# A change to a kernel

A Trainium2 kernel in Tile for eight cores. Each change is traced through the code before it is run; then its result is given, and at the end why.

## The inputs

From the reference program:

~~~python
D_MODEL = 2048
BATCH = 1
SEQ = 512
DEPTH = 1
CHUNK = 64
Q_BLOCK = 128
EPS = 1e-6
ROPE_THETA = 10000.0
M_HEADS = 4
M_DV = D_MODEL // 2 // M_HEADS
M_DQK = M_DV // 2
M_CONV = 4
GATE_CAP = 15.0
M_WIDTH = M_HEADS * M_DV
A_HEADS = 8
A_DH = D_MODEL // 2 // A_HEADS // 2
A_DV = 2 * A_DH
A_WIDTH = A_HEADS * A_DV
D_FF = -(-8 * D_MODEL // (3 * 256)) * 256
N_MQK = M_HEADS * M_DQK
IN_SIZES = (N_MQK, N_MQK, M_WIDTH, M_WIDTH, M_HEADS, M_HEADS,
            2 * A_HEADS * A_DH, 2 * A_HEADS * A_DH, A_WIDTH)
N_IN = sum(IN_SIZES)
kernel_name = "hybrid_mlstm_diffattn_block"
_drawn_inputs = setup_float32
def setup_float32(seed: int = 0) -> dict:
    key = jax.random.key(0)
    ks = jax.random.split(key, 20)
    f32 = jnp.float32
    def nrm(k, shape, s):
        return s * jax.random.normal(k, shape, f32)
    return {
        "x": nrm(ks[0], (BATCH, SEQ, D_MODEL), 1.0),
        "norm1_g": 1.0 + nrm(ks[1], (DEPTH, D_MODEL), 0.02),
        "w_in": nrm(ks[2], (DEPTH, D_MODEL, N_IN), D_MODEL ** -0.5),
        "conv_w": nrm(ks[3], (DEPTH, M_CONV, 2 * N_MQK), M_CONV ** -0.5),
        "conv_b": nrm(ks[4], (DEPTH, 2 * N_MQK), 0.02),
        "b_igate": nrm(ks[5], (DEPTH, M_HEADS), 0.1),
        "b_fgate": jnp.linspace(3.0, 6.0, M_HEADS, dtype=f32)[None, :] + nrm(ks[6], (DEPTH, M_HEADS), 0.1),
        "mnorm_g": 1.0 + nrm(ks[7], (DEPTH, M_HEADS, M_DV), 0.02),
        "lambda_q1": nrm(ks[8], (DEPTH, A_DH), 0.1),
        "lambda_k1": nrm(ks[9], (DEPTH, A_DH), 0.1),
        "lambda_q2": nrm(ks[10], (DEPTH, A_DH), 0.1),
        "lambda_k2": nrm(ks[11], (DEPTH, A_DH), 0.1),
        "subln_g": 1.0 + nrm(ks[12], (DEPTH, A_DV), 0.02),
        "w_out": nrm(ks[13], (DEPTH, M_WIDTH + A_WIDTH, D_MODEL), (M_WIDTH + A_WIDTH) ** -0.5),
        "norm2_g": 1.0 + nrm(ks[14], (DEPTH, D_MODEL), 0.02),
        "w_gate": nrm(ks[15], (DEPTH, D_MODEL, D_FF), D_MODEL ** -0.5),
        "w_up": nrm(ks[16], (DEPTH, D_MODEL, D_FF), D_MODEL ** -0.5),
        "w_down": nrm(ks[17], (DEPTH, D_FF, D_MODEL), D_FF ** -0.5),
        "final_g": 1.0 + nrm(ks[18], (D_MODEL,), 0.02),
    }
def setup_float32(seed=0):
    import zlib
    import numpy as np
    out = dict(_drawn_inputs(seed))
    spreads = {}
    factors = {'conv_b': 8.0,
     'b_igate': 64.0,
     'mnorm_g': 89.601,
     'lambda_k1': 8.0,
     'lambda_q2': 8.0,
     'subln_g': 65.441,
     'norm2_g': 12.471,
     'final_g': 22.878}
    for name, (base, spread) in spreads.items():
        noise = np.random.default_rng([zlib.crc32(name.encode()), seed]).standard_normal(out[name].shape)
        drawn = base * np.exp(spread * noise) if base else spread * noise
        out[name] = __import__('jax').numpy.asarray(drawn.astype(out[name].dtype))
    for name, factor in factors.items():
        out[name] = (out[name] * factor).astype(out[name].dtype)
    return out
def setup_inputs():
    return {k: jnp.asarray(v).astype(jnp.bfloat16) for k, v in setup_float32(0).items()}
~~~

## The kernel

This version passes the check below. Parts that the changes do not touch are left out, as marked.

~~~python
import math
import ml_dtypes
import numpy as np
import concourse.bass as bass
from concourse import mybir
ACT = mybir.ActivationFunctionType
ALU = mybir.AluOpType
BF = mybir.dt.bfloat16
F32 = mybir.dt.float32
AX = mybir.AxisListType
EPS = 1e-6
def input_shard_spec():
# ... lines 13 to 54 left out
def kernel(tc, ins, outs):
    nc = tc.nc
    G = [list(range(8))]
    PE, DVE, SC, POOL, SP = nc.tensor, nc.vector, nc.scalar, nc.gpsimd, nc.sync
    x = ins["x"][0]
    w_in = ins["w_in"][0].rearrange("(a p) n -> p a n", p=128)
# ... lines 61 to 63 left out
    cbf_d = nc.inline_tensor(c_rest, name="cbf")
    cf_d = nc.inline_tensor(_const_f32(), name="cf32")
    with tc.sbuf_pool(name="keep", bufs=1) as keep:
        ident_t = keep.tile([128, 128], BF, name="ident")
        cbf = keep.tile([128, 1408], BF, name="cbf_s")
        cf = keep.tile([128, 256], F32, name="cf_s")
        ident = ident_t[:]
        perm = cbf[:, 0:128]
        maskl = cbf[:, 128:256]
        maskr = cbf[:, 256:384]
        cos = cbf[:, 384:896]
        sin = cbf[:, 896:1408]
        identf = cf[:, 0:128]
        maskc = cf[:, 128:256]
        bufA = keep.tile([128, 12288], BF, tag="A", name="bufA")
        bufB = keep.tile([128, 12288], BF, tag="B", name="bufB")
        xT = bufB[:, 0:8192].rearrange("p (k t) -> p k t", k=16)
        wo = keep.tile([128, 16, 256], BF, name="wo")
        wg = keep.tile([128, 16, 768], BF, name="wg")
# ... lines 83 to 89 stand in the diff
        onesb = keep.tile([128, 1], BF, name="onesb")
        mhalf = keep.tile([128, 4], F32, name="mhalf")
        gfb = keep.tile([128, 256], BF, name="gfb")
        vec1 = keep.tile([2, 128], BF, name="vec1")
        vec2 = keep.tile([32, 128], BF, name="vec2")
        v1T = keep.tile([128, 2], F32, name="v1T")
        vT = keep.tile([128, 32], F32, name="vT")
        x1b = keep.tile([128, 2, 512], BF, name="x1b")
        rs2bc = keep.tile([128, 512], F32, name="rs2bc")
        rs2h = keep.tile([128, 256], F32, name="rs2h")
        def rstd_from(ss, n, out_t, width, eps=EPS):
            DVE.tensor_scalar(out_t, ss, 1.0 / n, eps, ALU.mult, ALU.add)
            POOL.tensor_tensor(out_t, out_t, mhalf[:, 0:width], ALU.pow)
        def row_mm(p, nat, t):
            PE.matmul(p[:, t * 128:(t + 1) * 128], lhsT=nat[:, t:t + 1].to_broadcast([128, 128]), rhs=identf, start=True, stop=True)
        def bcast_cols(nat, p, dst):
            for t in range(4):
                row_mm(p, nat, t)
            SC.copy(dst, p[:])
        wgr = ins["w_gate"][0].rearrange("(k p) n -> p k n", p=128)
        wur = ins["w_up"][0].rearrange("(k p) n -> p k n", p=128)
        def gate_load(dst, after=None):
# ... lines 112 to 115 left out
        def load_cols(w, wr, lo, n, src, after=None):
# ... lines 117 to 121 left out
        ):
          qkx_t = bufA[:, 0:4096].rearrange("p (r t) -> p r t", r=8)
          with (
            tc.collective(
                replica_groups=G,
                shared_outs=[xT, ss1g[:], qkx_t, hssg[:], xg[:], ss2g[:]] + [c[:] for c in catm + cata],
                sems=16,
            ) as cc,
            tc.manual_schedule(),
        ):
            s_ss1, s_qk, s_t0, s_t1, *s_rest = cc.sems
            s_h, s_cm, s_ca, s_x, s_s2 = (s_rest[2 * i:2 * i + 2] for i in range(5))
            def acc(shape=(128, 512), dt=F32):
                return ps.tile(list(shape), dt, tag="acc", bufs=6, name="acc")
            def tp(shape, dt=BF):
                return ps.tile(list(shape), dt, tag="tp", bufs=2, name="tp")
            def scr():
                return ea.tile([128, 515], F32, tag="scr", bufs=6, name="scr")
            def b1():
                return ea.tile([128, 512], BF, tag="b1", bufs=8, name="b1")
            def bcast(dst, src, sem, pat="R p f -> S p R f"):
                inc = cc.remote_dma_broadcast_einops(dst, src, remote_sem=sem, repeat=pat)
# ... lines 144 to 150 stand in the diff
            qkx = qkx_t
            xr = x.rearrange("(t p) d -> p t d", p=128)
            DVE.memset(vec2[:], 0.0)
            warm = b1()
# ... lines 155 to 168 stand in the diff
            POOL.dma_start(out=vec2[2:6, :], in_=ins["conv_w"][0])
            POOL.dma_start(out=vec2[6:7, :], in_=ins["conv_b"][:, :])
            POOL.dma_start(out=vec2[0:2, :], in_=ins["norm2_g"][0].rearrange("(a p) -> a p", p=128))
            POOL.dma_start(out=vec2[7:8, :], in_=ins["mnorm_g"][0])
            POOL.dma_start(out=vec2[8:9, :], in_=ins["subln_g"][:, :])
            POOL.dma_start(out=gb[:, 0, :], in_=ins["b_igate"][0].partition_broadcast(128))
            POOL.dma_start(out=gb[:, 1, :], in_=ins["b_fgate"][0].partition_broadcast(128))
# ... lines 176 to 181 stand in the diff
                    PE.matmul(pw[:], lhsT=warm[:, 0:128], rhs=warm[:], start=True, stop=True)
            warm_up(6)
            vp = tp([128, 2])
            PE.transpose(vp[:], vec1[:], ident[0:2, 0:2])
            DVE.tensor_copy(out=v1T[:], in_=vp[:])
            pxo = [acc((128, 512), BF) for m in range(2)]
            for m in range(2):
                for t in range(4):
                    PE.transpose(pxo[m][:, t * 128:(t + 1) * 128], xo[:, t, m * 128:(m + 1) * 128], ident)
            xTo = bufA[:, 5120:6144].rearrange("p (m t) -> p m t", m=2)
            DVE.tensor_scalar(xTo[:, 0, :], pxo[0][:], v1T[:, 0:1], None, ALU.mult)
# ... lines 193 to 227 stand in the diff
                for kk in range(lo, hi):
                    k = order[kk]
                    PE.matmul(p[:], lhsT=wT[i][:, k, :], rhs=xT[:, k, tsl], start=(kk == 0), stop=(kk == 15))
                    for f in between[:nb]:
                        f()
                    del between[:nb]
                assert not between
            rs1bc = ea.tile([128, 512], F32, name="rs1bc")
# ... lines 236 to 282 stand in the diff
            DVE.scalar_tensor_tensor(an0[:], gsb[:, 0, :], 15.0, nF[:], ALU.mult, ALU.add)
# ... lines 284 to 307 stand in the diff
            lr = lamr[:].rearrange("o (a b) d -> o a b d", b=2)
# ... lines 309 to 332 stand in the diff
                if c == 0:
                    pn[t] = acc((128, 256))
                for k in range(4 * c, 4 * c + 4):
                    PE.matmul(pn[t][:], lhsT=xT[:, k, t * 128:(t + 1) * 128], rhs=wN[:, k, :], start=(k == 0), stop=(k == 15))
            def nat_av(t):
                SC.activation(av[:, t, :], pn[t][:, 0:128], ACT.Copy, scale=rs1[:, t:t + 1])
            def nat_vx(t):
                DVE.tensor_scalar(vx[:, t, 0:128], pn[t][:, 128:256], rs1[:, t:t + 1], None, ALU.mult)
            rope = {}
            def rope_raw():
                rope["raw"] = rawq = b1()
                SC.activation(rawq[:], pq[:], ACT.Copy, scale=0.125)
# ... lines 345 to 356 left out
            def lam_mm():
                rope["l"] = pl = tp([128, 1], F32)
                PE.matmul(pl[:], lhsT=onesf[0:1, :], rhs=l1[:], start=True, stop=True)
            def lam_cp():
                DVE.tensor_copy(out=nlam[:], in_=rope["l"][:])
            emt = ea.tile([128, 4], F32, name="emt")
            Mc = ea.tile([128, 4], F32, name="Mc")
            def mc(h):
                hs = slice(2 * h, 2 * h + 2)
                DVE.tensor_reduce(Mc[:, hs], dM[:, hs, :], AX.X, ALU.add)
                DVE.tensor_tensor(emt[:, hs], nF[:, hs], Mc[:, hs], ALU.subtract)
            def emt_exp(h):
                hs = slice(2 * h, 2 * h + 2)
                SC.activation(emt[:, hs], emt[:, hs], ACT.Exp)
# ... lines 371 to 374 left out
            def a_score(i):
# ... lines 376 to 387 left out
            def a_max(i, c):
                o = at[i]
                DVE.tensor_reduce(o.mx[:, c:c + 1], o.s[c], AX.X, ALU.max, negate=True)
            def a_exp(i, c):
# ... lines 392 to 395 left out
            def a_rec(i):
                o = at[i]
                DVE.reciprocal(o.rr[:, 0:1], o.sm[:, 1:2])
            def a_fac(i):
                o = at[i]
                DVE.tensor_scalar(o.rr[:, 0:1], o.rr[:, 0:1], o.sm[:, 0:1], nlam[:], ALU.mult, ALU.mult)
            def a_mix(i):
                o = at[i]
                o.aa = b1()
                DVE.scalar_tensor_tensor(o.aa[:, 0:o.n], o.pp[:, 1, 0:o.n], o.rr[:, 0:1], o.pp[:, 0, 0:o.n], ALU.mult, ALU.add)
            def a_eps(i):
                o = at[i]
                POOL.tensor_scalar(o.ep[:], o.sm[:, 0:1], o.sm[:, 0:1], EPS, ALU.mult, ALU.mult)
            def a_tr(i):
# ... lines 410 to 413 left out
            def a_cp(i):
                o = at[i]
                o.aT = b1()
                SC.copy(o.aT[:, 0:o.n], o.pt[:, 0:o.n])
            def a_pv(i):
# ... lines 419 to 422 left out
            def a_sq(i):
                o = at[i]
                j = ea.tile([128, 128], BF, tag="aj", bufs=2, name="aj")
                SC.activation(j[:], o.po[:], ACT.Square, accum_out=o.so[:])
            def a_rms(i):
                o = at[i]
                DVE.tensor_scalar(o.so[:], o.so[:], 1.0 / 128.0, o.ep[:], ALU.mult, ALU.add)
            def a_pow(i):
                o = at[i]
                POOL.tensor_tensor(o.so[:], o.so[:], mhalf[:, 0:1], ALU.pow)
            def a_on(i):
                o = at[i]
                o.on = ea.tile([128, 128], BF, tag="on", bufs=2, name="on")
                DVE.tensor_scalar(o.on[:], o.po[:], o.so[:], None, ALU.mult)
            def a_out(i):
                o = at[i]
                o.pq = tp([128, 128])
                PE.transpose(o.pq[:], o.on[:], ident)
            def a_ha(i):
                SC.activation(haT[i // 2][:, (i % 2) * 128:(i % 2 + 1) * 128], at[i].pq[:], ACT.Copy, scale=gA[:])
            def send_ca(h):
                bcast(cata[h][:], haT[h][:], s_ca[h])
# ... lines 445 to 447 left out
            def decay(h, b):
# ... lines 449 to 455 left out
            def qk_copy():
                DVE.tensor_copy(out=qk[:], in_=qkx[:, bass.ds(head * 2, 2), :])
            pms = {}
            def m_score(h, b0):
# ... lines 460 to 464 left out
            def m_p(h, b0):
# ... lines 466 to 470 left out
            def m_num(h):
# ... lines 472 to 481 left out
            def m_sq(h):
# ... lines 483 to 486 left out
            def m_den(h):
# ... lines 488 to 494 left out
            def m_hss(h):
                o = mt[h]
                DVE.tensor_tensor(o.hss[:], o.ssn[:], o.dn[:, 0, :], ALU.mult)
            def send_h(h):
                bcast(hssg[:, h], mt[h].hss[:], s_h[h])
            def og_mm(h, c):
                if c == 0:
                    mt[h].pmo = acc((128, 256))
                projT(mt[h].pmo, 3, 4 * c, 4 * c + 4, tsl=slice(h * 256, h * 256 + 256))
            def og_mul(h):
                mt[h].og = og = scr()[:, 0:256]
                DVE.tensor_tensor(og[:], mt[h].pmo[:], rs1bc[:, h * 256:h * 256 + 256], ALU.mult)
            def og_tanh(h):
                og = mt[h].og
                SC.activation(og[:], og[:], ACT.Tanh, scale=0.5)
            def og_fin(h):
                og = mt[h].og
                POOL.tensor_scalar(og[:], og[:], gh[:], gh[:], ALU.mult, ALU.add)
            def m_hr(h):
                hr = mt[h].hr
                DVE.tensor_tensor(hr[:], hssg[:, h, bass.ds(head * 2, 1), :], hssg[:, h, bass.ds(head * 2 + 1, 1), :], ALU.add)
                DVE.tensor_scalar(hr[:], hr[:], 1.0 / 256, EPS, ALU.mult, ALU.add)
            def m_pow(h):
                hr = mt[h].hr
                POOL.tensor_tensor(hr[:], hr[:], mhalf[:, 0:2], ALU.pow)
            def m_h2(h):
# ... lines 521 to 524 left out
            def m_tr(h):
# ... lines 526 to 529 left out
            def m_hm(h):
                o = mt[h]
                o.hmT = ea.tile([128, 256], BF, name=f"hmT{h}")
                DVE.tensor_tensor(o.hmT[:], o.ph[:], o.og[:], ALU.mult)
            def send_cm(h):
                bcast(catm[h][:], mt[h].hmT[:], s_cm[h])
# ... lines 536 to 545 left out
            def w_ca(h, q):
                w_mm(h, q, True)
            def w_cm(h, q):
                w_mm(h, q, False)
            def w_x1g(h):
# ... lines 551 to 554 left out
            def send_x(h):
                bcast(xg[:, h], wt[h].x1g, s_x[h], "R p m t -> S p R m t")
            def w_x1(h):
                o = wt[h]
                o.x1 = scr()[:, 0:512].rearrange("p (m t) -> p m t", m=2)
                DVE.tensor_tensor(o.x1, o.po[:], xoT[:, h], ALU.add)
            def w_x1a(h):
# ... lines 562 to 566 left out
            def w_ss(h):
# ... lines 568 to 571 left out
            def w_sse(h):
                DVE.tensor_copy(out=ss2[:, h, :], in_=wt[h].pss[:])
                bcast(ss2g[:, h], ss2[:, h, :], s_s2[h])
            pgu = []
            def gu(p, w, j, hs, lo=0, hi=16):
                n = 512 if hs == slice(0, 2) else 256
                o = p[:, 0:512] if n == 512 else p[:, hs.start * 256:hs.start * 256 + 256]
                for k in range(lo, hi):
                    rhs = xg[:, hs, k // 2, k % 2, :]
                    PE.matmul(o.rearrange("p (h t) -> p h t", h=n // 256), lhsT=w[:, k, j * 128:(j + 1) * 128], rhs=rhs, start=(k == 0), stop=(k == 15))
            def gu_half(h, q):
                g = q // 4
                if h == 0 and q % 4 == 0:
                    pgu.append(acc())
                gu(pgu[g], wuh["w"] if g % 2 else wg, g // 2, slice(h, h + 1), (q % 4) * 4, (q % 4) * 4 + 4)
            def gua(q):
                gu_half(0, q)
            def gub(q):
                gu_half(1, q)
            wuh = {}
            def ld_wg0():
                load_cols(wg, wgr, 0, 256, bass.ds(odd * 768, 256))
            def ld_wu0():
                wuh["w"] = keep.tile([128, 12288], BF, tag="A", name="wu")[:].rearrange("p (k c) -> p k c", k=16)
                load_cols(wuh["w"], wur, 0, 256, bass.ds(odd * 768, 256))
            def ld_wg1():
                load_cols(wg, wgr, 256, 256, bass.ds(odd * 768 + 256, 256))
            def ld_wu1():
                load_cols(wuh["w"], wur, 256, 256, bass.ds(odd * 768 + 256, 256))
            def ld_wg2():
# ... lines 602 to 823 stand in the diff
            gub(11)
            gub(12)
            gub(13)
            gub(14)
            gub(15)
            wu = wuh["w"]
            load_cols(wg, wgr, 640, 128, slice(640, 768))
            load_cols(wu, wur, 640, 128, slice(640, 768))
            rs2 = keep.tile([128, 4], F32, name="rs2")
            DVE.tensor_reduce(rs2[:].rearrange("p (h i) -> p h i", h=2), ss2g[:].rearrange("p h r i -> p h i r"), AX.X, ALU.add)
            rstd_from(rs2[:], 2048, rs2[:], 4)
            pg2 = acc()
            gu(pg2, wg, 2, slice(0, 2), 0, 4)
            bcast_cols(rs2, tp([128, 512], F32), rs2bc[:])
            gu(pg2, wg, 2, slice(0, 2), 4, 16)
            DVE.tensor_copy(out=rs2h[:], in_=rs2bc[:, bass.ds(odd * 256, 256)])
            g0 = []
            for j in range(2):
                g = keep.tile([128, 512], F32, name=f"g{j}")
                DVE.tensor_tensor(g[:], pgu[2 * j][:], rs2bc[:], ALU.mult)
                u = keep.tile([128, 512], F32, name=f"u{j}")
                DVE.tensor_tensor(u[:], pgu[2 * j + 1][:], rs2bc[:], ALU.mult)
                g0.append((g, u))
            g2 = keep.tile([128, 512], F32, name="g2")
            DVE.tensor_tensor(g2[:], pg2[:], rs2bc[:], ALU.mult)
        with (
            tc.sbuf_pool(name="late", bufs=1, reuse_waits="tile") as la,
            tc.psum_pool(name="ps2", bufs=1, reuse_waits="tile") as ps2,
            tc.manual_schedule(),
        ):
# ... lines 854 to 863 stand in the diff
                    cc.wait_inc(sem, inc, acquire=[dst])
                def finish_act(j, pg, pu, n, rbc):
                    g, u = g0[j % 2]
                    if j == 2:
                        g = g2
                    if j > 1:
                        g, u = g[:, 0:n], u[:, 0:n]
                    if j > 2:
                        DVE.tensor_tensor(g[:], pg[:, 0:n], rbc, ALU.mult)
                    s = g
                    SC.activation(s[:], g[:], ACT.Silu)
                    if j > 1:
                        DVE.tensor_tensor(u[:], pu[:, 0:n], rbc, ALU.mult)
                    a = la.tile([128, n], BF, tag="a", bufs=2, name="a")
                    DVE.tensor_tensor(a[:], s[:], u[:], ALU.mult)
                    bcast(actg[j][:], a[:], sems[j])
                def load_wd(c):
                    k = c * 11
                    gate_load(wd[0:1, k:k + 1, 0:1])
                    SP.dma_start(out=wd[:, k:k + 11, :], in_=wdr[:, k:k + 11, :])
# ... lines 884 to 889 left out
                for j in range(2, 5):
# ... lines 891 to 893 left out
                    pu = acc()
                    gu(pu, wu, j, slice(0, 2))
                    finish_act(j, pg if j > 2 else None, pu, 512, rs2bc[:])
                pg, pu = acc(), acc()
                for p, w in ((pg, wg), (pu, wu)):
                    for k in range(16):
                        PE.matmul(p[:, 0:256], lhsT=w[:, k, 640:768], rhs=xg[:, bass.ds(odd, 1), k // 2, k % 2, :], start=(k == 0), stop=(k == 15))
                finish_act(5, pg, pu, 256, rs2h[:])
                pd = {}
                def down(t, js, shared):
                    tsl = slice(t * 128, (t + 1) * 128)
                    if t not in pd:
                        pd[t] = acc((128, 256))
                        for m in range(2):
                            PE.matmul(pd[t][:, m * 128:(m + 1) * 128], lhsT=x1b[:, m, tsl], rhs=ident, start=(m == 0), stop=False, skip_group_check=True)
                    p = pd[t]
                    for j in js:
                        for r in range(8):
                            PE.matmul(p[:], lhsT=actg[j][:, r, tsl], rhs=wd[:, (r // 2) * 11 + (r % 2) * 6 + j, :], start=False, stop=False, skip_group_check=True)
                    if shared:
                        for q in range(4):
# ... lines 915 to 932 stand in the diff
                fin_send(0)
                down(1, (4,), True)
                fin_send(1)
                down(2, range(5), True)
                fin_send(2)
                fin_store(0)
                down(3, range(5), True)
                fin_store(1)
                fin_send(3)
                fin_store(2)
                fin_store(3)
~~~

## The check

Each version is built for the chip and then run in the instruction-level simulator with its race detector on. The run must end, and the outputs must be finite and agree with the reference within bounds. A version can fail by a data race, a semaphore race, a deadlock, NaN or inf, wrong values, a read of memory that it has not written, or a refusal by the build. The simulator fills memory that was never written with NaN and refuses most reads of bytes that still belong to an earlier tile. Tile gives a tile its slot at its first write; tiles of one tag take their slots in the order in which the code first writes them, while other ready work may be reordered; a deadlock over slots is found when the kernel is built. The race detector takes semaphore waits and drains, with what follows from them, as order. Queue order serves between TensorE's matmuls and transposes, except in the row-tile case below; on another engine it does not order a compute instruction's write after an earlier compute instruction's read, whatever the distance. It also counts as data races, when nothing orders them, two engines on one PSUM bank and 32-partition quadrant, reads included; two matmuls from different row tiles of one tiling mode into one bank and quadrant; and two Pool instructions in which different Q7 cores both read or both write the same 16 partitions, the cores being counted from each operand's start partition. A wait on an engine's compute instruction covers its earlier compute instructions. Most reads of SBUF or PSUM bytes last written under another tensor's name are refused, padding included.

## Change 1, to the kernel above

~~~diff
--- before.py
+++ after.py
@@ -83,7 +83,7 @@
         catm = [keep.tile([128, 8, 256], BF, name=f"catm{h}") for h in range(2)]
         cata = [keep.tile([128, 8, 256], BF, name=f"cata{h}") for h in range(2)]
         xg = keep.tile([128, 2, 8, 2, 256], BF, name="xg")
-        ss1g = keep.tile([128, 8, 4], F32, name="ss1g")
+        ss1g = keep.tile([128, 8, 36], F32, name="ss1g")
         ss2g = keep.tile([128, 2, 8, 2], F32, name="ss2g")
         hssg = keep.tile([128, 2, 8, 2], F32, name="hssg")
         onesf = keep.tile([128, 128], F32, name="onesf")
@@ -144,7 +144,7 @@
                 cc.wait_inc(sem, inc, acquire=[dst])
             wT = [b[:, 8192 + i * 2048:10240 + i * 2048].rearrange("p (k c) -> p k c", k=16) for b in (bufA, bufB) for i in range(2)]
             wN = ea.tile([128, 16, 256], BF, name="wN")
-            wG = ea.tile([128, 16, 8], BF, name="wG")
+            wG = ea.tile([128, 2, 8], BF, name="wG")
             xo = bufA[:, 4096:5120].rearrange("p (t d) -> p t d", t=4)
             xoT = ea.tile([128, 2, 2, 256], F32, name="xoT")
             xog = ea.tile([128, 2, 2, 256], F32, name="xog")
@@ -155,14 +155,15 @@
             DVE.memset(warm[:], 0.0)
             SP.dma_start(out=xo, in_=xr)
             SC.dma_start(out=ident, in_=cid_d[:, :])
+            SP.dma_start(out=cbf[:], in_=cbf_d[:, :])
             SC.dma_start(out=vec1[:], in_=ins["norm1_g"][0].rearrange("(a p) -> a p", p=128))
-            SC.dma_start(out=wG[:], in_=w_in[:, :, 3072:3080])
+            SC.dma_start(out=cf[:], in_=cf_d[:, :])
             pid = nc.partition_id()
             head = pid // 2
             odd = pid % 2
             c0 = odd * 512 + head * 128
             SP.dma_start(out=wT[0], in_=w_in[:, :, bass.ds(c0, 128)])
-            SP.dma_start(out=cf[:], in_=cf_d[:, :])
+            SP.dma_start(out=wG[:], in_=w_in[:, bass.ds(pid * 2, 2), 3072:3080])
             G2, CW, CB, MG, SG = 0, 2, 6, 7, 8
             gb = ea.tile([128, 2, 4], BF, name="gb")
             lamr = ea.tile([1, 4, 64], BF, name="lamr")
@@ -176,6 +177,7 @@
             DVE.memset(onesf[:], 1.0)
             DVE.memset(onesb[:], 1.0)
             DVE.memset(mhalf[:], -0.5)
+            SC.activation(mhalf[0:1, 0:1], mhalf[0:1, 0:1], ACT.Copy)
             def warm_up(n):
                 pw = tp([128, 512], F32)
                 for i in range(n):
@@ -193,35 +195,63 @@
             SC.activation(xTo[:, 1, :], pxo[1][:], ACT.Copy, scale=v1T[:, 1:2])
             xTg = xT.rearrange("p (r m) t -> p r m t", m=2)
             bcast(xTg[:, :, 0, :], xTo[:, 0, :], s_t0)
-            ss1 = ea.tile([128, 4], F32, name="ss1")
+            pay = ea.tile([128, 36], F32, name="pay")
             for t in range(4):
                 sq = b1()[:, 0:256]
                 sl = xo[:, t, :]
                 if t % 2:
-                    SC.activation(sq[:], sl, ACT.Square, accum_out=ss1[:, t:t + 1])
+                    SC.activation(sq[:], sl, ACT.Square, accum_out=pay[:, t:t + 1])
                 else:
-                    DVE.scalar_tensor_tensor(sq[:], sl, 1.0, sl, ALU.mult, ALU.mult, accum_out=ss1[:, t:t + 1])
-            bcast(ss1g[:], ss1[:], s_ss1)
+                    DVE.scalar_tensor_tensor(sq[:], sl, 1.0, sl, ALU.mult, ALU.mult, accum_out=pay[:, t:t + 1])
+            warm_up(3)
+            pgt = tp([128, 32], F32)
+            for t in range(4):
+                for m in range(2):
+                    PE.matmul(pgt[:, t * 8:t * 8 + 8], lhsT=xTo[:, m, t * 128:(t + 1) * 128], rhs=wG[:, m, :], start=(m == 0), stop=(m == 1))
+            DVE.tensor_copy(out=pay[:, 4:36], in_=pgt[:])
+            bcast(ss1g[:], pay[:], s_ss1)
             bcast(xTg[:, :, 1, :], xTo[:, 1, :], s_t1)
             gate_load(wT[1][0:1, 0:1, 0:1])
             SP.dma_start(out=wT[1], in_=w_in[:, :, bass.ds(pid * 128 + 4104, 128)])
             SP.dma_start(out=wT[2], in_=w_in[:, :, bass.ds(pid * 128 + 3080, 128)])
-            SP.dma_start(out=cbf[:], in_=cbf_d[:, :])
             SP.dma_start(out=wN[:, :, 0:128], in_=w_in[:, :, bass.ds(pid * 128 + 5128, 128)])
             SP.dma_start(out=wN[:, :, 128:256], in_=w_in[:, :, bass.ds(pid * 128 + 1024, 128)])
-            warm_up(14)
+            warm_up(9)
             vp = tp([128, 32])
             PE.transpose(vp[:], vec2[:], ident[0:32, 0:32])
             DVE.tensor_copy(out=vT[:], in_=vp[:])
             for m in range(2):
                 SC.copy(xoT[:, :, m, :], pxo[m][:].rearrange("p (h t) -> p h t", h=2))
                 SC.activation(xog[:, :, m, :], pxo[m][:].rearrange("p (h t) -> p h t", h=2), ACT.Copy, scale=vT[:, G2 + m:G2 + m + 1])
+            gA = ea.tile([128, 1], F32, name="gA")
+            DVE.tensor_scalar(gA[:], vT[:, SG:SG + 1], 0.8, None, ALU.mult)
+            gh = ea.tile([128, 1], F32, name="gh")
+            DVE.tensor_scalar(gh[:], vT[:, MG:MG + 1], 0.5, None, ALU.mult)
+            gbf = ea.tile([128, 2], F32, name="gbf")
+            DVE.tensor_scalar(gbf[:], gb[:, :, bass.ds(head, 1)].rearrange("o j h -> o (j h)"), 1.0 / 15.0, None, ALU.mult)
+            zcol = ea.tile([128, 1], BF, name="zcol")
+            DVE.memset(zcol[:], 0.0)
+            tri = ea.tile([128, 128], F32, name="tri")
+            DVE.tensor_scalar(tri[:], maskc, 0.0, None, ALU.is_ge)
+            vx = ea.tile([128, 4, 130], BF, name="vx")
+            DVE.memset(vx[:, :, 128:130], 1.0)
+            u = scr()
+            DVE.memset(u[:, 0:3], 0.0)
+            red = ea.tile([128, 36], F32, name="red")
+            DVE.tensor_reduce(red[:], ss1g[:].rearrange("p r f -> p f r"), AX.X, ALU.add)
             rs1 = ea.tile([128, 4], F32, name="rs1")
-            DVE.tensor_reduce(rs1[:], ss1g[:].rearrange("p r t -> p t r"), AX.X, ALU.add)
-            rstd_from(rs1[:], 2048, rs1[:], 4)
+            rstd_from(red[:, 0:4], 2048, rs1[:], 4)
             for i, n in enumerate(("lambda_q1", "lambda_k1", "lambda_q2", "lambda_k2")):
                 POOL.dma_start(out=lamr[:, i, :], in_=ins[n][:, :])
             POOL.dma_start(out=gfb[:], in_=ins["final_g"][:].partition_broadcast(128))
+            gts = red[:, 4:36].rearrange("p (t c) -> p t c", c=8)
+            gsb = ea.tile([128, 2, 4], F32, name="gsb")
+            for j in (1, 0):
+                DVE.tensor_tensor(gsb[:, j, :], gts[:, :, bass.ds(head + 4 * j, 1)].rearrange("p t o -> p (t o)"), rs1[:], ALU.mult)
+                SC.activation(gsb[:, j, :], gsb[:, j, :], ACT.Tanh, scale=1.0 / 15.0, bias=gbf[:, j:j + 1])
+            er = ea.tile([128, 4], F32, name="er")
+            SC.activation(er[:], gsb[:, 1, :], ACT.Exp, scale=-15.0)
+            SC.activation(er[:], er[:], ACT.Ln, bias=1.0)
             EO = list(range(0, 16, 2)) + list(range(1, 16, 2))
             def projT(p, i, lo=0, hi=16, tsl=slice(0, 512), between=(), nb=1, order=range(16)):
                 between = list(between)
@@ -236,47 +266,18 @@
             p0 = acc()
             projT(p0, 0, 0, 8, order=EO)
             prs = acc()
-            pgt = tp([128, 4, 8], F32)
-            smalls = [lambda t=t: row_mm(prs, rs1, t) for t in range(4)]
-            smalls += [lambda t=t, k=k: PE.matmul(pgt[:, t, :], lhsT=xT[:, k, t * 128:(t + 1) * 128], rhs=wG[:, k, :], start=(k == 0), stop=(k == 15)) for t in range(4) for k in range(16)]
-            projT(p0, 0, 8, 16, order=EO, between=smalls[4:36] + smalls[:4] + smalls[36:], nb=9)
-            pk = acc()
+            for t in range(4):
+                row_mm(prs, rs1, t)
             SC.copy(rs1bc[:], prs[:])
+            projT(p0, 0, 8, 16, order=EO)
             cosr = ea.tile([128, 512], BF, name="cosr")
             sinr = ea.tile([128, 512], BF, name="sinr")
             POOL.tensor_tensor(cosr[:], cos, rs1bc[:], ALU.mult)
             POOL.tensor_tensor(sinr[:], sin, rs1bc[:], ALU.mult)
-            gA = ea.tile([128, 1], F32, name="gA")
-            DVE.tensor_scalar(gA[:], vT[:, SG:SG + 1], 0.8, None, ALU.mult)
-            gh = ea.tile([128, 1], F32, name="gh")
-            DVE.tensor_scalar(gh[:], vT[:, MG:MG + 1], 0.5, None, ALU.mult)
-            gbf = ea.tile([128, 2], F32, name="gbf")
-            DVE.tensor_scalar(gbf[:], gb[:, :, bass.ds(head, 1)].rearrange("o j h -> o (j h)"), 1.0 / 15.0, None, ALU.mult)
-            zcol = ea.tile([128, 1], BF, name="zcol")
-            DVE.memset(zcol[:], 0.0)
-            tri = ea.tile([128, 128], F32, name="tri")
-            DVE.tensor_scalar(tri[:], maskc, 0.0, None, ALU.is_ge)
-            vx = ea.tile([128, 4, 130], BF, name="vx")
-            DVE.memset(vx[:, :, 128:130], 1.0)
-            u = scr()
-            DVE.memset(u[:, 0:3], 0.0)
-            gsb = ea.tile([128, 2, 4], F32, name="gsb")
-            for j in (1, 0):
-                DVE.tensor_tensor(gsb[:, j, :], pgt[:, :, bass.ds(head + 4 * j, 1)].rearrange("p t o -> p (t o)"), rs1[:], ALU.mult)
-                SC.activation(gsb[:, j, :], gsb[:, j, :], ACT.Tanh, scale=1.0 / 15.0, bias=gbf[:, j:j + 1])
-            er = ea.tile([128, 4], F32, name="er")
-            SC.activation(er[:], gsb[:, 1, :], ACT.Exp, scale=-15.0)
-            SC.activation(er[:], er[:], ACT.Ln, bias=1.0)
             pf = tp([128, 4], F32)
-            cums = [lambda: PE.matmul(pf[:], lhsT=tri[:], rhs=er[:], start=True, stop=False, skip_group_check=True)]
-            cums += [lambda c=c: PE.matmul(pf[:, c:4], lhsT=onesf[:], rhs=er[:, 0:4 - c], start=False, stop=(c == 3), skip_group_check=True) for c in range(1, 4)]
-            projT(pk, 1, 0, 11)
-            projT(pk, 1, 11, 15, between=cums)
-            y = scr()[:, 0:512]
-            DVE.tensor_tensor(u[:, 3:515], p0[:], rs1bc[:], ALU.mult)
-            DVE.tensor_scalar(y[:], u[:, 3:515], vT[:, CW + 3:CW + 4], vT[:, CB:CB + 1], ALU.mult, ALU.add)
-            DVE.scalar_tensor_tensor(y[:], u[:, 0:512], vT[:, CW:CW + 1], y[:], ALU.mult, ALU.add)
-            DVE.scalar_tensor_tensor(y[:], u[:, 1:513], vT[:, CW + 1:CW + 2], y[:], ALU.mult, ALU.add)
+            PE.matmul(pf[:], lhsT=tri[:], rhs=er[:], start=True, stop=False, skip_group_check=True)
+            for c in range(1, 4):
+                PE.matmul(pf[:, c:4], lhsT=onesf[:], rhs=er[:, 0:4 - c], start=False, stop=(c == 3), skip_group_check=True)
             nF = ea.tile([128, 4], F32, name="nF")
             DVE.tensor_copy(out=nF[:], in_=pf[:])
             an0 = ea.tile([128, 4], F32, name="an0")
@@ -284,24 +285,28 @@
             an = ea.tile([128, 4], F32, name="an")
             DVE.tensor_scalar(an[:], an0[:], math.log(0.25 * 128 ** -0.5), None, ALU.add)
             pr = tp([128, 512], F32)
-            projT(pk, 1, 15, 16)
-            pq = acc()
-            projT(pq, 2, 0, 2)
-            projT(pq, 2, 2, 6, between=[lambda t=t: row_mm(pr, an0, t) for t in range(4)])
-            DVE.scalar_tensor_tensor(y[:], u[:, 2:514], vT[:, CW + 2:CW + 3], y[:], ALU.mult, ALU.add)
+            for t in range(4):
+                row_mm(pr, an0, t)
+            pk = acc()
+            projT(pk, 1)
+            y = scr()[:, 0:512]
+            DVE.tensor_tensor(u[:, 3:515], p0[:], rs1bc[:], ALU.mult)
+            DVE.tensor_scalar(y[:], u[:, 3:515], vT[:, CW + 3:CW + 4], vT[:, CB:CB + 1], ALU.mult, ALU.add)
+            for j in range(3):
+                DVE.scalar_tensor_tensor(y[:], u[:, j:j + 512], vT[:, CW + j:CW + j + 1], y[:], ALU.mult, ALU.add)
             th = scr()[:, 0:512]
             SC.activation(th[:], y[:], ACT.Tanh, scale=0.5)
+            Mr = scr()[:, 0:512]
+            DVE.tensor_tensor_scan(Mr[:], zcol[:].to_broadcast([128, 512]), pr[:], 0.0, ALU.max, ALU.max)
             qks = b1()
             DVE.scalar_tensor_tensor(qks[:], th[:], 1.0, y[:], ALU.add, ALU.mult)
+            nMd = scr()[:, 0:512].rearrange("p (t c) -> p t c", t=4)
+            POOL.tensor_tensor(nMd[:], maskc.unsqueeze(1).to_broadcast([128, 4, 128]), Mr[:].rearrange("p (t c) -> p t c", t=4), ALU.subtract)
             bcast(qkx[:], qks[:], s_qk)
-            Mr = scr()[:, 0:512]
-            DVE.tensor_tensor_scan(Mr[:], zcol[:].to_broadcast([128, 512]), pr[:], 0.0, ALU.max, ALU.max)
             gate_load(wT[3][0:1, 0:1, 0:1], qks[0:1, 0:1])
             SP.dma_start(out=wT[3], in_=w_in[:, :, bass.ds(pid * 128 + 2048, 128)])
             gate_load(wo[0:1, 0:1, 0:1])
             SP.dma_start(out=wo[:], in_=ins["w_out"][0].rearrange("(k p) n -> p k n", p=128))
-            nMd = scr()[:, 0:512].rearrange("p (t c) -> p t c", t=4)
-            POOL.tensor_tensor(nMd[:], maskc.unsqueeze(1).to_broadcast([128, 4, 128]), Mr[:].rearrange("p (t c) -> p t c", t=4), ALU.subtract)
             dM = scr()[:, 0:512].rearrange("p (t c) -> p t c", t=4)
             POOL.tensor_tensor(dM[:], identf.unsqueeze(1).to_broadcast([128, 4, 128]), Mr[:].rearrange("p (t c) -> p t c", t=4), ALU.mult)
             lp = ea.tile([1, 2, 64], F32, name="lp")
@@ -309,24 +314,26 @@
             DVE.tensor_tensor(lp[:], lr[:, :, 0, :], lr[:, :, 1, :], ALU.mult)
             ls = ea.tile([1, 2], F32, name="ls")
             DVE.tensor_reduce(ls[:], lp[:], AX.X, ALU.add)
+            SC.activation(ls[:], ls[:], ACT.Exp)
+            l1 = ea.tile([1, 1], F32, name="l1")
+            DVE.tensor_tensor(l1[:], ls[:, 0:1], ls[:, 1:2], ALU.subtract)
+            DVE.tensor_scalar(l1[:], l1[:], -1.0, -0.2, ALU.mult, ALU.add)
             rawk = b1()
             SC.copy(rawk[:], pk[:])
-            SC.activation(ls[:], ls[:], ACT.Exp)
             def perm_mm(raw):
                 pr = acc()
                 PE.matmul(pr[:], lhsT=perm, rhs=raw[:], start=True, stop=True)
                 return pr
+            pq = acc()
+            projT(pq, 2, 0, 4)
             prk = perm_mm(rawk)
-            projT(pq, 2, 6, 16)
+            projT(pq, 2, 4, 16)
             t1 = b1()
             DVE.tensor_tensor(t1[:], rawk[:], cosr[:], ALU.mult)
             t2 = b1()
             DVE.tensor_tensor(t2[:], prk[:], sinr[:], ALU.mult)
             kr = ea.tile([128, 512], BF, name="kr")
             DVE.tensor_tensor(kr[:], t1[:], t2[:], ALU.add)
-            l1 = ea.tile([1, 1], F32, name="l1")
-            DVE.tensor_tensor(l1[:], ls[:, 0:1], ls[:, 1:2], ALU.subtract)
-            DVE.tensor_scalar(l1[:], l1[:], -1.0, -0.2, ALU.mult, ALU.add)
             av = ea.tile([128, 4, 128], BF, name="av")
             pn = {}
             def nat_mm(t, c):
@@ -602,222 +609,218 @@
                 load_cols(wg, wgr, 512, 128, bass.ds(odd * 768 + 512, 128))
             def ld_wu2():
                 load_cols(wuh["w"], wur, 512, 128, bass.ds(odd * 768 + 512, 128))
-            nat_mm(0,0)
+            for h in range(2):
+                mc(h)
+                emt_exp(h)
+            for h in range(2):
+                for b in range(2 * h + 2):
+                    decay(h, b)
+            lam_mm()
+            lam_cp()
+            nat_mm(1,0)
             rope_raw()
-            nat_mm(1,0)
-            decay(1,0)
+            nat_mm(1,1)
             rope_t1()
             rope_mm()
-            decay(0,1)
-            mc(0)
-            nat_mm(1,1)
-            decay(0,0)
+            nat_mm(1,2)
+            qk_copy()
             rope_t2()
-            nat_mm(1,2)
-            emt_exp(0)
-            decay(1,3)
-            qk_copy()
-            decay(1,1)
-            lam_mm()
+            m_score(0,0)
+            nat_mm(1,3)
             rope_add()
-            m_score(0,0)
-            decay(1,2)
-            lam_cp()
-            mc(1)
-            a_score(2)
             m_p(0,0)
-            emt_exp(1)
-            nat_mm(1,3)
-            a_max(2,1)
             a_score(1)
             nat_av(1)
+            a_score(0)
+            nat_mm(0,0)
+            a_max(1,0)
+            a_max(1,1)
             nat_mm(0,1)
+            a_max(0,1)
+            a_exp(1,1)
+            a_max(0,0)
+            nat_mm(0,2)
+            nat_vx(1)
+            a_exp(1,0)
+            a_rec(1)
+            nat_mm(0,3)
+            ld_wg0()
+            a_exp(0,1)
+            a_fac(1)
+            a_eps(1)
+            og_mm(0,0)
+            nat_av(0)
+            a_mix(1)
+            a_exp(0,0)
+            og_mm(0,1)
+            a_rec(0)
+            a_fac(0)
+            a_eps(0)
+            a_tr(1)
+            og_mm(0,2)
+            a_mix(0)
+            a_cp(1)
+            nat_vx(0)
+            a_tr(0)
+            a_pv(1)
+            a_cp(0)
+            og_mm(0,3)
+            a_sq(1)
+            a_pv(0)
+            a_score(3)
+            og_mul(0)
+            a_sq(0)
+            m_num(0)
+            a_rms(1)
+            a_rms(0)
+            og_tanh(0)
+            nat_mm(2,0)
+            a_pow(0)
+            m_den(0)
+            m_sq(0)
+            nat_mm(2,1)
+            a_pow(1)
+            a_on(0)
+            nat_mm(3,0)
+            m_hss(0)
+            og_fin(0)
+            a_on(1)
+            a_max(3,1)
+            a_out(0)
+            nat_mm(3,1)
+            send_h(0)
+            a_ha(0)
+            m_hr(0)
+            a_out(1)
+            nat_mm(3,2)
+            a_exp(3,1)
+            a_max(3,0)
+            m_pow(0)
+            nat_mm(3,3)
+            a_ha(1)
+            a_rec(3)
+            a_exp(3,0)
+            m_score(1,0)
+            m_h2(0)
+            nat_mm(2,2)
+            send_ca(0)
+            nat_av(3)
+            m_p(1,0)
+            a_eps(3)
+            m_tr(0)
+            nat_mm(2,3)
+            m_hm(0)
+            m_score(1,2)
+            nat_vx(3)
+            nat_av(2)
+            a_score(2)
+            m_p(1,2)
+            send_cm(0)
+            w_ca(0,0)
+            ld_wu0()
+            a_max(2,1)
+            w_ca(0,1)
             a_max(2,0)
             a_exp(2,1)
-            a_max(1,0)
-            nat_mm(0,2)
+            w_ca(0,2)
+            nat_vx(2)
+            a_fac(3)
+            w_ca(0,3)
             a_exp(2,0)
-            nat_vx(1)
-            ld_wg0()
-            nat_mm(0,3)
-            a_max(1,1)
             a_rec(2)
+            a_mix(3)
+            w_cm(0,0)
             a_eps(2)
-            a_exp(1,1)
-            a_score(0)
             a_fac(2)
-            og_mm(0,0)
-            a_max(0,1)
-            a_exp(1,0)
-            a_max(0,0)
-            og_mm(0,1)
-            a_rec(1)
+            w_cm(0,1)
             a_mix(2)
-            nat_av(0)
-            a_eps(1)
-            og_mm(0,2)
-            a_fac(1)
-            a_exp(0,1)
-            a_mix(1)
-            og_mm(0,3)
-            a_exp(0,0)
-            nat_vx(0)
-            a_tr(1)
-            a_eps(0)
-            a_score(3)
-            og_mul(0)
-            ld_wu0()
-            a_cp(1)
-            a_rec(0)
-            m_num(0)
-            og_tanh(0)
-            a_fac(0)
-            a_pv(1)
-            nat_mm(2,0)
-            a_mix(0)
-            og_fin(0)
-            a_sq(1)
-            m_den(0)
-            m_sq(0)
-            a_tr(0)
-            nat_mm(2,1)
-            a_cp(0)
-            a_max(3,1)
-            nat_mm(2,2)
-            a_rms(1)
-            nat_mm(2,3)
-            a_exp(3,1)
-            a_max(3,0)
-            a_pow(1)
-            m_score(1,0)
-            a_on(1)
-            a_exp(3,0)
-            a_pv(0)
-            og_mm(1,0)
-            a_rec(3)
-            m_p(1,0)
-            a_sq(0)
-            a_out(1)
-            m_score(1,2)
-            a_eps(3)
-            a_ha(1)
-            a_rms(0)
-            nat_mm(3,0)
-            m_hss(0)
-            nat_av(2)
-            a_fac(3)
-            a_pow(0)
-            a_mix(3)
-            nat_mm(3,1)
-            send_h(0)
-            nat_mm(3,2)
-            a_on(0)
-            m_hr(0)
-            nat_mm(3,3)
-            m_p(1,2)
-            m_pow(0)
-            a_out(0)
+            w_cm(0,2)
+            w_cm(0,3)
+            a_tr(2)
+            w_x1g(0)
+            m_num(1)
+            a_cp(2)
             a_tr(3)
-            nat_vx(2)
-            nat_av(3)
-            og_mm(1,1)
-            a_ha(0)
-            m_h2(0)
-            a_cp(3)
-            a_tr(2)
-            nat_vx(3)
-            og_mm(1,2)
-            send_ca(0)
-            a_cp(2)
-            m_tr(0)
-            m_num(1)
-            m_hm(0)
-            a_pv(3)
-            m_den(1)
             m_sq(1)
             a_pv(2)
+            m_den(1)
+            og_mm(1,0)
+            a_cp(3)
+            send_x(0)
+            og_mm(1,1)
+            m_hss(1)
+            w_x1(0)
+            a_sq(2)
+            a_pv(3)
+            a_rms(2)
+            og_mm(1,2)
+            a_sq(3)
+            a_pow(2)
+            w_x1a(0)
             og_mm(1,3)
-            send_cm(0)
-            a_sq(2)
-            a_sq(3)
-            m_hss(1)
-            w_ca(0,0)
-            a_rms(2)
-            og_mul(1)
-            a_pow(2)
-            w_ca(0,1)
             a_rms(3)
-            og_tanh(1)
+            a_on(2)
             a_pow(3)
-            a_on(2)
-            send_h(1)
-            w_ca(0,2)
-            og_fin(1)
-            m_hr(1)
             a_out(2)
-            w_ca(0,3)
             a_on(3)
             a_ha(2)
+            og_mul(1)
+            send_h(1)
+            a_out(3)
+            w_ss(0)
+            a_ha(3)
+            gua(0)
+            m_hr(1)
+            og_tanh(1)
+            w_sse(0)
             m_pow(1)
-            a_out(3)
-            w_cm(0,0)
-            a_ha(3)
+            gua(1)
+            send_ca(1)
+            gua(2)
+            og_fin(1)
             m_h2(1)
-            w_cm(0,1)
-            send_ca(1)
+            gua(3)
             m_tr(1)
-            w_cm(0,2)
+            gua(4)
             m_hm(1)
-            w_cm(0,3)
+            w_ca(1,0)
             send_cm(1)
-            w_x1g(0)
-            w_ca(1,0)
             w_ca(1,1)
-            w_x1(0)
             w_ca(1,2)
-            send_x(0)
-            w_x1a(0)
             w_ca(1,3)
+            ld_wg1()
+            gua(5)
             w_cm(1,0)
             w_cm(1,1)
             w_cm(1,2)
             w_cm(1,3)
-            gua(0)
+            gua(6)
             w_x1g(1)
-            gua(1)
-            w_x1(1)
-            gua(2)
-            send_x(1)
-            gua(3)
-            w_x1a(1)
-            gua(4)
-            gua(5)
-            ld_wg1()
-            gua(6)
             gua(7)
             gua(8)
+            w_x1(1)
+            send_x(1)
             gua(9)
+            w_x1a(1)
             gua(10)
             gua(11)
+            gua(12)
             ld_wu1()
-            gua(12)
-            w_ss(0)
             gua(13)
-            w_sse(0)
             gua(14)
+            w_ss(1)
             gua(15)
+            w_sse(1)
             gub(0)
             gub(1)
             ld_wg2()
             gub(2)
             gub(3)
-            w_ss(1)
             gub(4)
-            w_sse(1)
             gub(5)
             gub(6)
+            gub(7)
             ld_wu2()
-            gub(7)
             gub(8)
             gub(9)
             gub(10)
@@ -854,10 +857,13 @@
             def acc(shape=(128, 512), dt=F32):
                 return ps2.tile(list(shape), dt, tag="acc", bufs=8, name="acc")
             actg = [la.tile([128, 8, 512 if j < 5 else 256], BF, name=f"actg{j}") for j in range(6)]
-            fing = [la.tile([128, 8, 129], F32, name=f"fing{t}") for t in range(4)]
+            fing = [la.tile([128, 8, 128], F32, name=f"fing{t}") for t in range(4)]
+            fssg = [la.tile([128, 8], F32, name=f"fssg{t}") for t in range(4)]
+            gfs = la.tile([128, 256], F32, name="gfs")
+            DVE.tensor_scalar(gfs[:], gfb[:], 2048.0 ** 0.5, None, ALU.mult)
             wd = keep.tile([128, 12288], BF, tag="B", name="wd")[:, 0:11264].rearrange("p (k c) -> p k c", k=44)
             wdr = ins["w_down"][0].rearrange("(k p) n -> p k n", p=128)
-            with tc.collective(replica_groups=G, shared_outs=[a[:] for a in actg + fing], sems=10) as cc:
+            with tc.collective(replica_groups=G, shared_outs=[a[:] for a in actg + fing + fssg], sems=14) as cc:
                 sems = cc.sems
                 def bcast(dst, src, sem, pat="R p f -> S p R f"):
                     inc = cc.remote_dma_broadcast_einops(dst, src, remote_sem=sem, repeat=pat)
@@ -915,18 +921,24 @@
                             PE.matmul(p[:], lhsT=actg[5][:, 2 * q + t // 2, (t % 2) * 128:(t % 2 + 1) * 128], rhs=wd[:, q * 11 + 5, :], start=False, stop=(q == 3), skip_group_check=True)
                 def fin_send(t):
                     p = pd[t]
-                    fin = la.tile([128, 129], F32, tag="fin", bufs=2, name="fin")
+                    fin = la.tile([128, 128], F32, tag="fin", bufs=2, name="fin")
+                    fss = la.tile([128, 1], F32, tag="fss", bufs=2, name="fss")
                     j = la.tile([128, 256], BF, tag="fj", bufs=2, name="fj")
-                    DVE.tensor_tensor(fin[:, 0:128].bitcast(BF), p[:], gfb[:], ALU.mult)
-                    SC.activation(j[:], p[:], ACT.Square, accum_out=fin[:, 128:129])
+                    SC.activation(j[:], p[:], ACT.Square, accum_out=fss[:])
+                    DVE.tensor_tensor(fin[:].bitcast(BF), p[:], gfs[:], ALU.mult)
+                    bcast(fssg[t][:], fss[:], sems[10 + t], "R p f -> S p (R f)")
                     bcast(fing[t][:], fin[:], sems[6 + t])
                 def fin_store(t):
                     r = la.tile([128, 1], F32, tag="r", bufs=2, name="r")
-                    DVE.tensor_reduce(r[:], fing[t][:, :, 128:129].rearrange("p r o -> p o r"), AX.X, ALU.add)
-                    rstd_from(r[:], 2048, r[:], 1)
+                    j = la.tile([128, 8], F32, tag="j8", bufs=2, name="j8")
+                    DVE.scalar_tensor_tensor(j[:], fssg[t][:], 2048 * EPS / 8, onesf[:, 0:8], ALU.add, ALU.mult, accum_out=r[:])
+                    POOL.tensor_tensor(r[:], r[:], mhalf[:, 0:1], ALU.pow)
                     ot = la.tile([128, 8, 256], BF, tag="ot", bufs=2, name="ot")
-                    DVE.tensor_scalar(ot[:], fing[t][:, :, 0:128].bitcast(BF), r[:], None, ALU.mult)
-                    SP.dma_start(out=out[t * 128:(t + 1) * 128, :].rearrange("p (r c) -> p r c", r=8), in_=ot[:])
+                    for c in range(2):
+                        rs = slice(c * 4, c * 4 + 4)
+                        DVE.tensor_scalar(ot[:, rs, :], fing[t][:, rs, :].bitcast(BF), r[:], None, ALU.mult)
+                        q = SC if (t == 3 and c == 1) else SP
+                        q.dma_start(out=out[t * 128:(t + 1) * 128, c * 1024:(c + 1) * 1024].rearrange("p (r c) -> p r c", r=4), in_=ot[:, rs, :])
                 down(0, range(4), False)
                 down(1, range(4), False)
                 down(0, (4,), True)
~~~

### Trace

1. Hunks in order.
 - `ss1g` grows to [128,8,36] in `keep`.
 - `wG` shrinks to [128,2,8]. `cbf` and `cf` loads move, and `wG` is loaded through `bass.ds(pid * 2, 2)`.
 - A Copy on `mhalf[0:1,0:1]` is added.
 - `pay` replaces `ss1`. Its columns 4:36 come from a local gate matmul through `pgt` (tag `tp`), and it is sent on `s_ss1`. `red` sums it, and the gate chain and small constants move up.
 - `pgt` and the interleaved small matmuls leave the projections; `pf`, `pr`, `pk` and `pq` are reordered.
 - The schedule of helper calls is reordered.
 - Late pool: `fing` narrows; `fssg`, `gfs`, `fss`, `j8` are new; sems go from 10 to 14; the store is split over SP and SC.

2. Gate columns and rows. The sizes 512+512+1024+1024 give 3072, so 3072:3080 are the eight gate columns. Is the row slice right? `w_in` is `(a p) n -> p a n`, so `a` has 16 tiles. A core's `xTo` slot m lands at `xTg[:, r, m]`, hence k = 2r+m. Rows pid*2 and pid*2+1 match m = 0, 1. The sum over r in `red` then equals the old sum over 16 k. Both operands are bf16, K is 128, and the output is [128,8].

3. `pgt` accumulation. t=0: m=0 starts, m=1 adds into columns 0:8. t=1 starts and clears the bank's bits, as the Trainium skill states for PSUM, but columns 0:8 are finished and their data stays. t=3 ends at column 32. No group is open across another's start. `DVE.tensor_copy(out=pay[:, 4:36], ...)` reads it after its writers.

4. Who writes all of `pay` before it is sent? Odd t come from SC, even t from DVE, and columns 4:36 from the copy: 4+32 = 36, none unwritten. The destination pattern "R p f -> S p R f" gives [128,8,36], equal to `ss1g`. The `wait_inc(... acquire=[dst])` in the helper covers the reduce. `red` is [128,36]; `rs1` is written by `rstd_from`, and columns 4:36 stay raw and are multiplied by `rs1`. `gts[:, :, head+4j]` picks igate at j=0 and fgate at j=1.

5. Moved constants. `gA`, `gh` need `vT`, copied just above; `gbf` needs `gb`, loaded by POOL earlier; `tri` needs `cf`, now on the SC queue before use. `cos` and `sin` in `cbf` are loaded on SP earlier than before. The `mhalf` Copy follows the memset and precedes the Pool reads; Tile tracks all three accesses.

6. `tp`, two buffers: warm, `vp`, warm, `pgt`, warm, `vp`, `pf`, `pr`, `pl`. `pf` is read by `nF`, `pr` by the scan, each on DVE before a later tile needs the slot. `an0` depends on `pf`, not on `pr`, so no cycle. Later: `a_out(2)`, `a_ha(2)`, `a_out(3)`, and `w_ss(0)`, if it takes a `tp` tile, needs only the slot freed by `a_ha(2)`.

7. `acc`, six buffers. After `pxo`: `p0`, `prs`, `pk`, `pq`, `prk`. `p0` is freed by the conv on DVE and `prs` by the SC copy. Then `pn[1]`, the rope tile, `m_score(0,0)`. How many tiles `a_score` takes is left out; with two each, `pn[1]` + 2 + 2 + `pn[0]` is 6. Middle: two for score 3, the numerator, `pn[2]` and `pn[3]` is 5; po0, a `tp` tile, is freed by `a_on(0)`, which waits on SC and POOL only. Last: `pgu` 0 to 3 and the second `w_` tile is 5. No release waits for a later PE instruction in these printed lines.

8. Reordered helpers, first trip: `a_exp(1,1)`, `a_exp(1,0)`, `a_rec(1)`, `a_fac(1)`, `a_mix(1)`, `a_tr(1)`; `nat_av(0)` and `nat_av(1)` precede `a_pv(1)`. Middle: `nat_vx(1)`, `nat_vx(0)` precede `m_num(0)`, and `send_h(0)` precedes `m_hr(0)`. Last: `send_ca(1)` before `w_ca(1,0)`, `send_cm(1)` before `w_cm(1,0)`, `send_x(1)` before `gub(0)`. For i=3, `a_rec(3)` follows `a_exp(3,1)`, and `a_eps(3)`, `a_fac(3)` follow `a_exp(3,0)`. `m_sq(1)` now precedes `m_den(1)`; their bodies are left out, while the printed `m_hss` uses `ssn` and `dn` after both.

9. Does `gua(12)` read `wu` before `ld_wu1`? g=3 gives j=1, columns 128:256. `ld_wu0` loads 0:256, so `ld_wu1` (256:512) is not needed. `gua(8)` likewise lies in `ld_wg0`. Tag A's `wu` follows `qk_copy`, the last printed reader of `qkx`.

10. `scr`, six buffers: `u`, `y`, `th`, `Mr`, `nMd`, `dM` keep their order. Later og0, x1, og1, x1 take slots whose readers come long before.

11. Final norm. p·gf·√2048·(Σss + 2048·eps)^(-1/2) equals p·gf·rsqrt(mean+eps). `j` adds 2048·EPS/8 to each of eight cells, and `accum_out` sums them to Σss + 2048·EPS. `onesf[:, 0:8]` is ones. `gfs` is [128,256] fp32 in SBUF, and `p` is the only PSUM input. `fin[:].bitcast(BF)` is [128,256].

12. Semaphores: indices 6..9 for `fing`, 10..13 for `fssg`, 14 in all, and 0..5 for `actg`; none shared. `fssg` is in `shared_outs`, and "R p f -> S p (R f)" gives 8 cells. SC's Square and the DVE multiply read one bank of one tile, `p`; Tile serializes a same-bank pair of two engines within a tile. The halves of `ot` are written c=0 (0:4) and c=1 (4:8), each stored after its write; DRAM columns 0:1024 and 1024:2048 are disjoint.

13. Space in the late phase, bytes per partition. `keep`: 4096 for constants, 49152, 8192, 24576, 16384, 16384, `ss1g` 1152, the small tiles, `x1b` 2048, `rs2bc` 2048, `rs2h` 1024, five `g`/`u` tiles 10240: 137344. Late: `actg` 45056, `fing` 16384, `fssg` 128, `gfs` 1024, `fin` 1024, `fss` 64, `fj` 1024, `r` 64, `j8` 64, `ot` 8192, `a` 2048: 75072. Total 212416 against 208 KiB, 212992, which the Trainium skill gives as about what is usable. It fits by a few hundred bytes, provided no left-out line allocates more in either pool.

14. Forecast. No ordering, value or slot fault follows from the printed lines. The tightest point is the margin of a few hundred bytes; the riskiest new access is the `red` reduce of gate partials from eight cores, closed by `acquire=[dst]` on `s_ss1`. A pass is expected, with a build refusal over space the main rival.

Verdict before the run: it passes the check (chance of passing: 69 in 100).

### Result

The version passed the check.

## Why change 1 passed

A near version was refused by the build:

~~~text
AssertionError: tensor_scalar on nc.gpsimd: op0=add and op1=pow must each be one of bypass, add, subtract, mult, max, min, is_equal, is_gt, is_ge, is_le, is_lt, the Pool engine's TENSOR_SCALAR op set (neuron-cc: NCC_IXCG966 "Instruction engine check failed (Pool)"; a bit-vector op pair is a Vector-engine-only form there, NCC_IBIR766). not_equal and the bit-vector ops run on nc.vector.tensor_scalar; divide, pow, mod and abs_max on neither engine's tensor_scalar
~~~

From that version to this one:

~~~diff
--- before.py
+++ after.py
@@ -931,6 +931,7 @@
                 def fin_store(t):
                     r = la.tile([128, 1], F32, tag="r", bufs=2, name="r")
-                    DVE.tensor_reduce(r[:], fssg[t][:], AX.X, ALU.add)
-                    POOL.tensor_scalar(r[:], r[:], 2048 * EPS, -0.5, ALU.add, ALU.pow)
+                    j = la.tile([128, 8], F32, tag="j8", bufs=2, name="j8")
+                    DVE.scalar_tensor_tensor(j[:], fssg[t][:], 2048 * EPS / 8, onesf[:, 0:8], ALU.add, ALU.mult, accum_out=r[:])
+                    POOL.tensor_tensor(r[:], r[:], mhalf[:, 0:1], ALU.pow)
                     ot = la.tile([128, 8, 256], BF, tag="ot", bufs=2, name="ot")
                     for c in range(2):
~~~

The easiest place to break was the rewritten final norm in `fin_store`, where the add of epsilon and the power -1/2 no longer go through `rstd_from`. The near version did both in one Pool instruction, `POOL.tensor_scalar(r[:], r[:], 2048 * EPS, -0.5, ALU.add, ALU.pow)`. The message refused it: `pow` is outside Pool's TENSOR_SCALAR set, and on neither engine's `tensor_scalar`. That rule comes from the message.

This version splits the work. `DVE.scalar_tensor_tensor(j[:], fssg[t][:], 2048 * EPS / 8, onesf[:, 0:8], ALU.add, ALU.mult, accum_out=r[:])` adds 0.000256 to each of eight cells; the accumulated sum is Σss + 0.002048. The power is then `POOL.tensor_tensor(r[:], r[:], mhalf[:, 0:1], ALU.pow)`, the tensor form that `rstd_from` and `a_pow` already use in the earlier passing kernel, with the exponent -0.5 as a tensor. The added `ACT.Copy` on one cell of `mhalf` leaves it -0.5.

The factor `2048.0 ** 0.5` in `gfs` makes the product equal to p·gf·rsqrt(mean + eps).

The moved gate sums hold because the 128-row tiles `pid * 2` and `pid * 2 + 1` of `w_in` match slots m = 0 and 1 of the core's `xTo`, and the reduce of `ss1g` is a read of a buffer in `acquire=[dst]`, so it waits for the count.

On a chip. No chip run of this version is shown, and a pass in the simulator leaves that open.

The trace in hindsight. Step 11 came nearest to the deciding place: its algebra for the norm is right, but it did not ask whether the Pool power is a legal form, which the near version shows was the live risk.

Step 7 is false in "which waits on SC and POOL only": before `a_on(0)`, the chain after `a_pv` runs `a_sq` on SC, `a_rms` on DVE and `a_pow` on POOL. The conclusion that the slot closes no cycle is unharmed.

Step 13 recounts to 137344 + 75072 = 212416, with a few hundred bytes left of about 208 KiB. The result settles that space sufficed. The slot counts of steps 6 and 7 rest on left-out bodies (`a_score`, `w_ss`, `m_num`); the pass settles only that the build found no cycle.

To carry over. When epsilon and the -1/2 power are folded into new instructions, check each op against the set its instruction form allows on that engine: here `pow` passes in Pool `tensor_tensor` and is refused in `tensor_scalar`.
